# A change to a kernel

A Trainium2 kernel in Tile. Each change is traced through the code before it is run; then its result is given, and at the end why.

## The inputs

From the reference program:

~~~python
D_MODEL = 1024
BATCH = 1
SEQ = 1024
DEPTH = 1
GRID_W = 64
CTX_LEN = 256
N_DIR = 2
RET_HEADS = 4
RET_DK = 128
RET_DV = 128
RET_WIDTH = RET_HEADS * RET_DV
RET_CHUNK = 128
RWKV_HEADS = 8
RWKV_N = 64
RWKV_WIDTH = RWKV_HEADS * RWKV_N
DECAY_LORA = 32
AAA_LORA = 32
GATE_LORA = 96
D_FF = 2816
N_MOD = 9
ROPE_BASE = 10000.0
NORM_EPS = 1e-6
RET_GN_EPS = 1e-5
RWKV_GN_EPS = 64e-5
IN_SPLITS = (RET_WIDTH, 2 * RET_WIDTH, 3 * RET_WIDTH, 4 * RET_WIDTH,
             4 * RET_WIDTH + RWKV_WIDTH, 4 * RET_WIDTH + 2 * RWKV_WIDTH, 4 * RET_WIDTH + 3 * RWKV_WIDTH,
             4 * RET_WIDTH + 3 * RWKV_WIDTH + D_MODEL)
IN_WIDTH = 4 * RET_WIDTH + 3 * RWKV_WIDTH + 2 * D_MODEL
kernel_name = 'hybrid_retention_rwkv7_macaron_dit'
_first_inputs = setup_inputs
_narrow_inputs = setup_inputs
~~~

The reference program's inputs, by name, type and shape:

~~~text
x: float32 [1, 1024, 1024]
c: float32 [1, 1024]
ctx: float32 [1, 256, 1024]
c_ctx: float32 [1024]
w_mod: float32 [1, 1024, 9216]
b_mod: float32 [1, 9216]
g_ffn1: float32 [1, 1024]
ffn1_w_gate: float32 [1, 1024, 2816]
ffn1_w_up: float32 [1, 1024, 2816]
ffn1_w_down: float32 [1, 2816, 1024]
g_mix: float32 [1, 1024]
w_in: float32 [1, 1024, 5632]
ret_decay_logit: float32 [1, 2, 4]
w_ret_o: float32 [1, 512, 1024]
rwkv_mu_rkv: float32 [1, 3, 512]
rwkv_mu_x: float32 [1, 3, 1024]
rwkv_w0: float32 [1, 2, 512]
rwkv_w1: float32 [1, 2, 1024, 32]
rwkv_w2: float32 [1, 2, 32, 512]
rwkv_a0: float32 [1, 2, 512]
rwkv_a1: float32 [1, 2, 1024, 32]
rwkv_a2: float32 [1, 2, 32, 512]
rwkv_g1: float32 [1, 1024, 96]
rwkv_g2: float32 [1, 96, 512]
rwkv_k_k: float32 [1, 512]
rwkv_k_a: float32 [1, 512]
rwkv_r_k: float32 [1, 8, 64]
rwkv_ln_w: float32 [1, 512]
rwkv_ln_b: float32 [1, 512]
w_rwkv_o: float32 [1, 512, 1024]
w_out: float32 [1, 1024, 1024]
g_ffn2: float32 [1, 1024]
ffn2_w_gate: float32 [1, 1024, 2816]
ffn2_w_up: float32 [1, 1024, 2816]
ffn2_w_down: float32 [1, 2816, 1024]
g_final: float32 [1024]
~~~

## The kernel

This version passes the check below. Parts that the changes do not touch are left out, as marked.

~~~python
import math
from contextlib import ExitStack
import numpy as np
import concourse.bass as bass
import concourse.tile as tile
from concourse import mybir
from concourse.masks import make_identity
from concourse._compat import with_exitstack
F32 = mybir.dt.float32
F32R = mybir.dt.float32r
AF = mybir.ActivationFunctionType
ALU = mybir.AluOpType
PSUM = bass.MemoryType.PSUM
P = 128
D = 1024
KT = 8
TL = 1024
TC = 256
T = TL + TC
DFF = 2816
NF = DFF // P
EPS = 1e-6
GROUPS = ((0, 512, 0), (512, 512, 0), (1024, 256, 1))
class Kern:
    def __init__(self, tc, a):
        self.tc, self.nc, self.a = tc, tc.nc, a
    def rsqrt(self, pool, x, n, tag):
        nc, rows = self.nc, x.shape[0]
        s = pool.tile([rows, n], F32, tag=tag + "s", name=tag + "s")
        nc.scalar.activation(s, x, AF.Sqrt)
        y = pool.tile([rows, n], F32, tag=tag + "y", name=tag + "y")
        nc.vector.reciprocal(out=y, in_=s)
        t = pool.tile([rows, n], F32, tag=tag + "t", name=tag + "t")
        nc.vector.tensor_tensor(out=t, in0=y, in1=y, op=ALU.mult)
        nc.vector.tensor_tensor(out=t, in0=t, in1=x, op=ALU.mult)
        nc.vector.tensor_scalar(out=t, in0=t, scalar1=-0.5, scalar2=1.5, op0=ALU.mult, op1=ALU.add)
        nc.vector.tensor_tensor(out=y, in0=y, in1=t, op=ALU.mult)
        return y
    def wpools(self, ctx, nraw, nsplit, parts=1, **k):
        self.wraw = ctx.enter_context(self.tc.tile_pool(name="wraw", bufs=nraw, **k))
        self.wspl = ctx.enter_context(self.tc.tile_pool(name="wspl", bufs=nsplit, **k))
        self.parts = parts
    def unit(self, src, shape=1):
        nc = self.nc
        hi = self.wspl.tile([P, 1024], F32R, tag="whi", name="whi")
        lo = self.wspl.tile([P, 1024], F32R, tag="wlo", name="wlo")
        n, k = 1024 // self.parts, shape // self.parts
        for i in range(self.parts):
            raw = self.wraw.tile([P, n], F32, tag="wraw", name="wraw")
# ... lines 50 to 57 left out
    def cols(self, w, c0):
        return self.unit(w[:, c0:c0 + P].rearrange("(k p) c -> p k c", p=P), KT)
    def mm3(self, ps, w, ws, x, xs, start, stop, full=None):
        mm = self.nc.tensor.matmul
        xs = (full, xs) if full else xs
        mm(ps, w[0][:, ws], x[0][xs], start=start, stop=False)
        mm(ps, w[0][:, ws], x[1][xs], start=False, stop=False)
        mm(ps, w[1][:, ws], x[0][xs], start=False, stop=stop)
    def proj(self, ps, w, u, n):
        for k in range(KT):
            self.mm3(ps, w, slice(k * P, (k + 1) * P), u, (slice(None), k, slice(0, n)), k == 0, k == KT - 1)
    def bcast_rows(self, r, nb, pp, tag="nps"):
        rb = pp.tile([P, 512], F32, tag=tag, name="nrb")[:, :nb * P]
        for j in range(nb):
            self.nc.tensor.matmul(rb[:, j * P:(j + 1) * P], r[:, j:j + 1].to_broadcast([P, P]), self.ident, start=True, stop=True)
        return rb
    def inv_rms(self, ssq, nb, pool):
        ms = pool.tile([P, 4], F32, tag="nms", name="nms")[:, :nb]
        self.nc.vector.tensor_scalar(out=ms, in0=ssq, scalar1=1.0 / D, scalar2=EPS, op0=ALU.mult, op1=ALU.add)
        return self.rsqrt(pool, ms, nb, "nr%d" % nb)
    def sum_squares(self, h, c0, n, pool, pp, tag="nps"):
        nc = self.nc
        acc = pool.tile([P, 512], F32, tag="nacc", name="nacc")[:, :n]
        for k in range(KT):
            sq = acc if k == 0 else pool.tile([P, 512], F32, tag="nsq", name="nsq", bufs=2)[:, :n]
# ... lines 83 to 86 left out
        ps = pp.tile([P, 512], F32, tag=tag, name="nps")
# ... lines 88 to 90 left out
    def norm_rows(self, h, c0, n, pool, pp, tag="nps"):
        nb = n // P
        return self.bcast_rows(self.inv_rms(self.sum_squares(h, c0, n, pool, pp, tag), nb, pool), nb, pp, tag)
    def modulate(self, h, u, c0, n, rb, sc, sh, pool, nt=4):
        nc = self.nc
        for k in range(KT):
            t = pool.tile([P, 512], F32, tag="nt", name="nt", bufs=nt)[:, :n]
# ... lines 98 to 106 left out
    def columns(self, names, pool, pp, eng, tag):
        nc = self.nc
        rows = sum(n for _, n in names)
        t = pool.tile([P, P], F32, tag="vrow", name="vrow", bufs=1)
        r = 0
        for nm, n in names:
# ... lines 113 to 117 left out
        ps = pp.tile([P, 512], F32, tag="tp", name="vps")
        nc.tensor.transpose(ps[:, :rows], t[:rows, :], self.ident[:rows, :rows])
        v = self.keep.tile([P, rows], F32, tag=tag, name=tag)
        nc.vector.tensor_copy(out=v, in_=ps[:, :rows])
        r = 0
        for nm, n in names:
            self.vec[nm] = v[:, r:r + n]
            r += n
    def mod_first(self, pool, pm, pp, between):
        nc = self.nc
        ps = [pm.tile([P, 512], F32, tag="modr%d" % j, name="modr%d" % j) for j in range(4)]
        for k in range(KT):
            between(k)
            for i in range(2):
                w = pool.tile([P, 1024], F32, tag="modw", name="modw", bufs=16)
# ... lines 133 to 135 left out
        rows = [pool.tile([P, 1024], F32, tag="modw", name="modrow", bufs=16)[:2] for i in range(2)]
# ... lines 137 to 142 left out
        pt = pp.tile([P, 512], F32, tag="tp", name="modt")
# ... lines 144 to 146 left out
    def mod_out(self, ch, ps, nv):
        nc = self.nc
        out = []
        for v in range(nv):
            o = self.keep.tile([P, 8], F32, tag="mod%d_%d" % (ch, v), name="mod%d_%d" % (ch, v))
            nc.vector.tensor_tensor(out=o, in0=ps[:, v:v + 2 * 8:2], in1=self.vec["b_mod"][:, ch * 8:(ch + 1) * 8], op=ALU.add)
            out.append(o)
        return out
    def mod_dve(self, ch, nv, pool, pp, tag):
        nc = self.nc
        st = {}
        def piece(hf):
            if hf == 0:
                st["ps"] = pp.tile([P, 512], F32, tag=tag, name="modps")
            ps = st["ps"]
            acc = [pool.tile([P, 512], F32, tag="macc%d" % v, name="macc%d" % v, bufs=1) for v in range(nv)]
            c0 = ch * D + hf * 512
            for k in range(KT):
                w = pool.tile([P, 512], F32, tag="modw", name="modw")
# ... lines 166 to 179 left out
    def scale_of(self, g, m, name):
        o = self.keep.tile([P, 8], F32, tag=name, name=name)
        self.nc.vector.scalar_tensor_tensor(out=o, in0=m, scalar=1.0, in1=g, op0=ALU.add, op1=ALU.mult)
        return o
    def ffn(self, ctx, u, h, groups, wg, wu, wd, gates, G, extra=(), done=None, cut=512, two=False, **where):
        nc, tc = self.nc, self.tc
        hp = ctx.enter_context(tc.tile_pool(name="hid", bufs=G + 1, **where))
        tp = ctx.enter_context(tc.tile_pool(name="hidt", bufs=2, **where))
        pg = ctx.enter_context(tc.tile_pool(name="psgu", bufs=4, space=PSUM))
        pd = ctx.enter_context(tc.tile_pool(name="psd", bufs=3, space=PSUM))
        self.pg, self.pd = pg, pd
        extra = list(extra)
        def hidden(g_, u_, grp):
            c0, n, v = grp
            psg = pg.tile([P, 512], F32, tag="gu", name="psg")[:, :n]
            self.proj(psg, g_, u[c0], n)
            psu = pg.tile([P, 512], F32, tag="gu", name="psu")[:, :n]
            self.proj(psu, u_, u[c0], n)
            s = tp.tile([P, 512], F32, tag="sg", name="sg")[:, :n]
            nc.scalar.activation(s, psg, AF.Silu)
            nc.vector.tensor_tensor(out=s, in0=s, in1=psu, op=ALU.mult)
            hh = hp.tile([P, n], F32R, tag="hh%d" % c0, name="hh")
            nc.scalar.activation(hh, s, AF.Copy)
            hl = hp.tile([P, n], F32R, tag="hl%d" % c0, name="hl")
            nc.vector.tensor_tensor(out=hl, in0=s, in1=hh.bitcast(F32), op=ALU.subtract)
            return hh, hl
        def down(fs, grp, o=0, w=None):
            c0, n, v = grp
            w = w or n
            for m in range(KT):
                ps = pd.tile([P, 512], F32, tag="psd", name="psd")[:, :w]
                for i, (wd_, hid) in enumerate(fs):
                    self.mm3(ps, wd_, slice(m * P, (m + 1) * P), hid, slice(o, o + w), i == 0, i == len(fs) - 1, full=slice(None))
                hs = h[:, m, c0 + o:c0 + o + w]
                nc.vector.scalar_tensor_tensor(out=hs, in0=ps, scalar=gates()[v][:, m:m + 1], in1=hs, op0=ALU.mult, op1=ALU.add)
# ... lines 215 to 232 left out
        after = []
        def finish(grp, fs):
            c0, n, v = grp
            for o in range(0, n, cut):
                w = min(cut, n - o)
                down(fs, grp, o, w)
                if done:
                    after.append(lambda t=c0 + o, w=w: done(t, w))
# ... lines 241 to 255 left out
    def start(self, ctx, h, u):
        nc, tc, a = self.nc, self.tc, self.a
        sp = ctx.enter_context(tc.tile_pool(name="s0", bufs=2, side="right"))
        sm = ctx.enter_context(tc.tile_pool(name="s0w", bufs=1))
        pp = ctx.enter_context(tc.tile_pool(name="s0p", bufs=2, space=PSUM, side="right"))
        pm = ctx.enter_context(tc.tile_pool(name="s0m", bufs=1, space=PSUM))
        self.columns([("c", 8), ("c_ctx", 8)], sp, pp, nc.sync, "vecc")
        self.cs = self.keep.tile([P, KT, 2], F32, tag="cs", name="cs")
        nc.scalar.activation(self.cs[:, :, 0], self.vec["c"], AF.Silu)
        nc.scalar.activation(self.cs[:, :, 1], self.vec["c_ctx"], AF.Silu)
        ssq = {c0: sp.tile([P, 4], F32, tag="ssq%d" % c0, name="ssq", bufs=1)[:, :n // P] for c0, n, v in GROUPS}
        def tokens(c0, j):
            tb = c0 // P + j
            xt = sp.tile([P, D], F32, tag="xt", name="xt")
# ... lines 270 to 273 left out
            for half in range(2):
                ps = pp.tile([P, 512], F32, tag="tp", name="xps")
# ... lines 276 to 283 left out
        def rows(c0, n):
            return self.bcast_rows(self.inv_rms(ssq[c0], n // P, sp), n // P, pp)
        def between(k):
            if k % 2 == 0:
                tokens(0, k // 2)
            if k == 1:
                self.columns([("b_mod", 72), ("g_ffn1", 8), ("g_mix", 8), ("g_ffn2", 8), ("g_final", 8)], sp, pp, nc.scalar, "vec0")
# ... lines 291 to 299 left out
    def ffn1(self, ctx, h, u, done):
# ... lines 301 to 303 left out
        def pools(name, bufs):
            now[:] = [sx.enter_context(tc.tile_pool(name=name, bufs=bufs, side="right")), sx.enter_context(tc.tile_pool(name=name + "p", bufs=1, space=PSUM, side="right"))]
        def swap():
            sx.close()
            pools("n2", 1)
        pools("modp", 3)
        def gate1():
            for p in self.mod_dve(2, 2, *now, "mps"):
                p()
            for v in range(2):
                g = self.keep.tile([P, 8], F32, tag="g1_%d" % v, name="g1_%d" % v)
                nc.vector.tensor_scalar(out=g, in0=self.mods[2][v], scalar1=0.5, scalar2=None, op0=ALU.mult)
                gates.append(g)
        side = [gate1]
# ... lines 318 to 321 left out
LAT = ((0, 512), (512, 512))
ALL = ((0, 512), (512, 512), (1024, 256))
TURN = (ALL[0], ALL[2], ALL[1])
PADW = 1284
def pcol(c0):
    return c0 + 1 if c0 < TL else c0 + 3
class Mixer:
    def __init__(self, K, cst):
        self.K, self.nc, self.tc, self.a, self.cst = K, K.nc, K.tc, K.a, cst
        self.dram = {}
    def scratch(self, ctx):
        pool = ctx.enter_context(self.tc.tile_pool(name="dram", bufs=1, space=bass.MemoryType.DRAM))
        for nm, shape in (("h", [P, KT, TL]), ("r", [4, P, TL]), ("k", [4, P, T]), ("v", [4, P, T]), ("kk", [4, P, T]), ("wah", [P, T]), ("wal", [P, T]), ("na0", [4, P, T]), ("na1", [4, P, T]), ("td0", [4, P, T]), ("td1", [4, P, T]),
                          ("g", [4, P, TL]), ("q", [4, P, TL]), ("rk", [4, P, T]), ("rv", [4, P, T]), ("sg", [4, P, TL]),
                          ("gret", [KT, P, TL]), ("grw", [KT, P, TL])):
            self.dram[nm] = pool.tile(shape, F32, tag=nm, name="d_" + nm)
        for i in range(2):
            self.dram["u", i] = pool.tile([P, KT, T], F32, tag="u%d" % i, name="d_u%d" % i)
        for p in range(8):
            for nm, shape in (("bv", [4, P, P]), ("y", [P, 512]), ("rw", [4, P, P])):
                self.dram[nm, p] = pool.tile(shape, F32, tag=nm + str(p), name="d_" + nm + str(p))
    def split(self, hi, lo, src, eng=None):
        nc = self.nc
        nc.scalar.activation(hi, src, AF.Copy)
        (eng or nc.vector).tensor_tensor(out=lo, in0=src, in1=hi.bitcast(F32), op=ALU.subtract)
    def zero_pads(self, pad):
        nc = self.nc
        nc.gpsimd.memset(pad[:, 0:1], 0.0)
        nc.gpsimd.memset(pad[:, TL + 1:TL + 3], 0.0)
        nc.gpsimd.memset(pad[:, PADW - 1:PADW], 0.0)
    def lora(self, u, pool, pp, pk):
# ... lines 353 to 355 left out
        for part in range(2):
            ncol = P if part == 0 else 96
            groups = ALL if part == 0 else LAT
            raw = pool.tile([P, KT, P], F32, tag="lraw", name="lraw", bufs=1)[:, :, :ncol]
# ... lines 360 to 367 left out
            wb = pool.tile([P, KT, P], F32, tag="lwb", name="lwb", bufs=1)[:, :, :ncol]
# ... lines 369 to 372 left out
            wa = pool.tile([P, KT, P], F32, tag="lwa", name="lwa", bufs=1)[:, :, :ncol]
            nc.vector.scalar_tensor_tensor(out=wa, in0=wb, scalar=-2.0, in1=raw, op0=ALU.mult, op1=ALU.add)
            sp = []
            for w, nm in ((wa, "a"), (wb, "b")):
                hi = K.wspl.tile([P, KT, P], F32R, tag="whi", name="lhi")[:, :, :ncol]
                lo = K.wspl.tile([P, KT, P], F32R, tag="wlo", name="llo")[:, :, :ncol]
                self.split(hi, lo, w, nc.gpsimd)
                sp.append((hi, lo))
            def pr(ps, w, c0, n):
                for k in range(KT):
                    us = (slice(None), k, slice(0, n))
                    nc.tensor.matmul(ps, w[0][:, k], u[c0][0][us], start=k == 0, stop=False)
                    nc.tensor.matmul(ps, w[0][:, k], u[c0][1][us], start=False, stop=False)
                    nc.tensor.matmul(ps, w[1][:, k], u[c0][0][us], start=False, stop=k == KT - 1)
            if part == 0:
                w2 = self.lora_weights(pool)
            pad = pool.tile([P, PADW], F32, tag="pad", name="lpad")[:ncol]
            self.zero_pads(pad)
            for c0, n in groups:
                ps = pp.tile([P, 512], F32, tag="mm", name="lps")[:ncol, :n]
                pr(ps, sp[1], c0, n)
                nc.scalar.activation(pad[:, pcol(c0):pcol(c0) + n], ps, AF.Copy)
            if part:
                g2 = pool.tile([P, 512], F32, tag="lt", name="g2")[:96]
                nc.sync.dma_start(out=g2, in_=a["rwkv_g2"][0])
                g2h, g2l = (pool.tile([P, 512], F32R, tag="g2" + s, name="g2" + s, bufs=1)[:96] for s in "hl")
                self.split(g2h, g2l, g2)
            for c0, n in groups:
                ps = pp.tile([P, 512], F32, tag="mm", name="lps")[:ncol, :n]
                pr(ps, sp[0], c0, n)
                t = pool.tile([P, 512], F32, tag="lt", name="lt")[:ncol, :n]
# ... lines 404 to 406 left out
                if part == 0:
                    nc.scalar.activation(t[:64], t[:64], AF.Tanh)
                    th, tl = (pool.tile([P, 512], F32R, tag="lw" + s, name="lw" + s, bufs=1)[:, :n] for s in "hl")
# ... lines 410 to 415 left out
                th, tl = (pool.tile([P, 512], F32R, tag="lg" + s, name="lg" + s)[:96] for s in "hl")
                self.split(th, tl, t)
                def out(c0=c0, n=n, th=th, tl=tl):
                    for hp in range(4):
                        ps = pk.tile([P, 512], F32, tag="kk", name="gps")
                        hs = slice(hp * P, (hp + 1) * P)
                        for j, (x, y) in enumerate(((g2h, th), (g2h, tl), (g2l, th))):
                            nc.tensor.matmul(ps, x[:, hs], y, start=j == 0, stop=j == 2)
                        o = pool.tile([P, 512], F32, tag="lo", name="lo")
                        nc.scalar.activation(o, ps, AF.Copy)
                        nc.sync.dma_start(out=self.dram["g"][hp, :, c0:c0 + n], in_=o)
                late.append(out)
        return late
    def lora_weights(self, pool):
        nc, v = self.nc, self.K.vec
        w2 = pool.tile([96, 4, 512], F32R, tag="l2w", name="l2w", bufs=1)
        for q in range(4):
            src = self.a["rwkv_w2" if q < 2 else "rwkv_a2"][0, q % 2]
            raw = pool.tile([P, 512], F32, tag="lt", name="l2r")[:96]
# ... lines 435 to 438 left out
        self.hw0 = pool.tile([P, 16], F32, tag="hw0", name="hw0", bufs=1)
        for j, nm in enumerate(("rwkv_w0", "rwkv_a0")):
# ... lines 441 to 443 left out
    def lora_out(self, c0, n, w2, pool, pk):
        nc = self.nc
        st = {}
        def piece(q):
            if q == 0:
                st["x"] = pool.tile([96, 4, 512], F32R, tag="l2x", name="l2x", bufs=1)[:, :, :n]
# ... lines 450 to 453 left out
            for h0 in (0, 2):
                self.turns = self.turns[1:] + self.turns[:1]
                o = pool.tile([P, KT, P], F32, tag=self.turns[0], name="l2o", bufs=1).rearrange("p k c -> p (k c)").rearrange("p (h t) -> p h t", h=2)[:, :, :n]
                for j in range(2):
                    hp = h0 + j
                    ps = pk.tile([P, 512], F32, tag="l2", name="l2ps", bufs=2)[:, :n]
# ... lines 460 to 465 left out
    def rkv(self, u, pool, pp, pk):
        nc, K, a = self.nc, self.K, self.a
        mu = K.vec["rwkv_mu_rkv"]
        om = K.keep.tile([P, 12], F32, tag="om", name="om")
        nc.vector.tensor_scalar(out=om, in0=mu, scalar1=-1.0, scalar2=1.0, op0=ALU.mult, op1=ALU.add)
        hm = K.keep.tile([P, 12], F32, tag="hm", name="hm")
        nc.vector.tensor_scalar(out=hm, in0=mu, scalar1=0.5, scalar2=None, op0=ALU.mult)
        late = []
        def heads(j, nm, hps):
            groups = LAT if j == 0 else ALL
            ws = [K.cols(a["w_in"][0], 2048 + 512 * j + hp * P) for hp in hps]
            pads = [pool.tile([P, PADW], F32, tag="pad", name="rpad") for hp in hps]
            for pad in pads:
                self.zero_pads(pad)
            for c0, n in groups:
                for w, pad in zip(ws, pads):
                    ps = pp.tile([P, 512], F32, tag="mm", name="rps")[:, :n]
# ... lines 483 to 487 left out
            for hp, pad in zip(hps, pads):
                s = pool.tile([P, T], F32, tag="rs", name="rs", bufs=3)
# ... lines 490 to 502 left out
        for j, nm in ((2, "v"), (0, "r")):
# ... lines 504 to 507 left out
    def unit_keys(self, hp, k, pool, pp):
        nc, K = self.nc, self.K
        kc = K.vec["rwkv_k_k"][:, hp:hp + 1]
        for c0, n in ALL:
            ks = k[:, c0:c0 + n]
            sq, x, y = (pool.tile([P, 512], F32, tag="kk%d" % i, name="kk%d" % i, bufs=1)[:, :n] for i in range(3))
            nc.scalar.activation(sq, ks, AF.Square, scale=kc)
            ps = pp.tile([P, 512], F32, tag="kk", name="kkps")[:, :n]
# ... lines 516 to 525 left out
    def groups(self, which, u, here=False):
        for c0, n in which:
            for k in range(KT):
                for i in range(2):
                    if not here:
                        self.nc.sync.dma_start(out=u[i][:, k, :n].bitcast(F32), in_=self.dram["u", i][:, k, c0:c0 + n])
            yield c0, n, u
            here = False
    def block(self, u, n, col, pp):
        ps = pp.tile([P, 512], F32, tag="f", name="fps")[:, :n]
        self.K.proj(ps, self.K.cols(self.a["w_in"][0], col), u, n)
        return ps
    def qkvg(self, u, pool, pp):
        nc, a = self.nc, self.a
        for c0, n, u in self.groups(TURN, u, True):
            lat = c0 < TL
            if lat:
                cs = {}
                for k in ("cos", "sin"):
                    cs[k] = pool.tile([P, 512], F32, tag=k, name=k, bufs=1)
                    nc.sync.dma_start(out=cs[k], in_=a["cst_" + k][:, c0:c0 + n])
            for hd in range(4):
                for i, nm in enumerate(("q", "rk", "rv", "sg")):
# ... lines 549 to 551 left out
                    t = pool.tile([P, 512], F32, tag="gs", name="gs")[:, :n]
# ... lines 553 to 557 left out
                    if i < 2 and lat:
                        sw = pool.tile([P, 512], F32, tag="rsw", name="rsw", bufs=1)
# ... lines 560 to 566 left out
    def gates(self, u, pool, pp):
        for c0, n, u in self.groups(LAT[::-1], u, True):
            for m0, nm in ((3584, "gret"), (4608, "grw")):
                for m in range(8):
                    ps = self.block(u, n, m0 + m * P, pp)
                    g = pool.tile([P, 512], F32, tag="gs", name="gs")
                    self.nc.scalar.activation(g, ps, AF.Tanh, scale=0.5)
                    self.nc.sync.dma_start(out=self.dram[nm][m, :, c0:c0 + n], in_=g)
def host_consts():
# ... lines 576 to 593 left out
    for z in range(2):
        ta, tr = (t if z == 0 else 63 - t), t
        ja, jr = (j if z == 0 else 63 - j), j
        for e in range(2):
            A, R = slice(ab(e), ab(e) + 64), slice(64 - ab(e), 128 - ab(e))
# ... lines 599 to 602 left out
C = 64
def ab(c):
    return 0 if c % 2 else 64
CE = math.exp(-0.5)
PAIRS = ([8, 9] + list(range(8)), [9, 8] + list(range(7, -1, -1)))
class Rwkv(Mixer):
    def consts_b(self, keep):
        nc, K, a, cst = self.nc, self.K, self.a, self.cst
        v = K.vec
        self.ka2 = keep.tile([P, 8], F32, tag="ka2", name="ka2")
        nc.vector.tensor_scalar(out=self.ka2[:, 0:4], in0=v["rwkv_k_a"], scalar1=-1.0, scalar2=None, op0=ALU.mult)
        nc.vector.tensor_scalar(out=self.ka2[:, 4:8], in0=v["rwkv_k_a"], scalar1=-1.0, scalar2=1.0, op0=ALU.mult, op1=ALU.add)
        self.cc = keep.tile([P, 2], F32, tag="cc", name="cc")
        nc.vector.memset(self.cc[:, 0:1], -0.5 * CE)
        nc.vector.memset(self.cc[:, 1:2], 0.5 * CE)
        self.one = keep.tile([P, 8, 65], F32, tag="one", name="one")
        nc.vector.memset(self.one, 0.0)
        nc.vector.memset(self.one[:, :, 0:1], 1.0)
        self.S = [keep.tile([P, 4, P], F32, tag="S%d" % z, name="S%d" % z) for z in range(2)]
        for z in range(2):
            nc.vector.memset(self.S[z], 0.0)
    def prep(self, s, z, ring, tmp, pp):
        nc, K = self.nc, self.K
        TT = nc.vector.tensor_tensor
# ... lines 627 to 630 left out
        for nm in ("r", "k", "v", "kk")[0 if lat else 1:]:
            d[nm] = tmp.tile([P, 4, P], F32, tag="in_" + nm, name="in_" + nm)
            nc.sync.dma_start(out=d[nm], in_=self.dram[nm][:, :, t0:t0 + P].rearrange("h p t -> p h t"))
        w = tmp.tile([P, 8, 65], F32, tag="w", name="w", bufs=2)
        wi = tmp.tile([P, 8, 65], F32, tag="wi", name="wi", bufs=2)
        ta = tmp.tile([P, 4, P], F32, tag="ta", name="ta", bufs=2)
        m = tmp.tile([P, 4, P], F32, tag="m", name="m", bufs=2)
        for x, nm in ((m, "td"), (ta, "na")):
# ... lines 639 to 650 left out
        ar = ring.tile([P, 4, 4, C], F32, tag="ar", name="ar")
        bk = tmp.tile([P, 4, 4, C], F32, tag="bk", name="bk")
        pc = ring.tile([P, 8], F32, tag="pc", name="pc")
# ... lines 654 to 665 left out
        ar = ar.rearrange("p h f t -> p h (f t)").rearrange("p h (c x) -> p h c x", x=P)
        bk = bk.rearrange("p h f t -> p h (f t)").rearrange("p h (c x) -> p h c x", x=P)
        g = ring.tile([P, 2, 4, 2, P], F32, tag="g", name="g")
        for h0 in range(0, 4, 2):
            pss = [pp.tile([P, 2, 2, P], F32, tag="mm", name="gps") for h in range(2)]
# ... lines 671 to 676 left out
            for h in range(2):
                if lat:
                    TT(out=g[:, :, h0:h0 + 2, h].rearrange("p e j x -> p j e x"), in0=pss[h], in1=self.cst["msk"][:, z].unsqueeze(1).to_broadcast([P, 2, 2, P]), op=ALU.mult)
                else:
                    for e in range(2):
                        xs = slice(ab(e), ab(e) + C)
                        TT(out=g[:, e, h0:h0 + 2, h, xs], in0=pss[h][:, :, e, xs], in1=self.cst["msk"][:, z, e:e + 1, xs].to_broadcast([P, 2, C]), op=ALU.mult)
        if z == 0 and lat:
            x = d["r"]
            for hp in range(4):
                nc.vector.scalar_tensor_tensor(out=x[:, hp], in0=m[:, hp], scalar=K.vec["rwkv_r_k"][:, hp:hp + 1], in1=x[:, hp], op0=ALU.mult, op1=ALU.mult)
            ps = pp.tile([P, 4, P], F32, tag="mm", name="bops")
            for hp in range(4):
                nc.tensor.matmul(ps[:, hp], self.cst["blk"], x[:, hp], start=True, stop=True)
            TT(out=x, in0=d["v"], in1=ps, op=ALU.mult)
            nc.sync.dma_start(out=self.dram["bv", p].rearrange("h p t -> p h t"), in_=x)
        nc.gpsimd.tensor_tensor(out=bk.rearrange("p h c x -> p (h c) x"), in0=bk.rearrange("p h c x -> p (h c) x"), in1=pc.unsqueeze(2).to_broadcast([P, 8, P]), op=ALU.mult)
        bt = ring.tile([P, 4, 2, P], F32, tag="bt", name="bt")
        for h0 in range(0, 4, 2):
            ps = pp.tile([P, 2, 2, P], F32, tag="mm", name="btps")
# ... lines 697 to 700 left out
        wv = ring.tile([P, 4, 2, P], F32, tag="wv", name="wv")
        ps = pp.tile([P, 4, P], F32, tag="mm", name="vtps")
        for hp in range(4):
            nc.tensor.transpose(ps[:, hp], d["v"][:, hp], K.ident)
        for e in range(2):
            r = slice(64 * e, 64 * e + 64)
            nc.scalar.activation(wv[r, :, e], ps[r], AF.Copy)
        return {"p": p, "ar": ar, "g": g, "bt": bt, "wv": wv, "pc": pc}
    def inverse(self, g, eng, tmp):
        nc = self.nc
        d0, d1 = (self.scr.tile([2, 2, 8, 32, 32], F32, tag="scr%d" % i, name="scr%d" % i) for i in range(2))
        n = tmp.tile([P, 32, 32], F32, tag="invn", name="invn", bufs=2)
        x = tmp.tile([P, 8, 32], F32, tag="invx", name="invx", bufs=2)
        t = tmp.tile([P, 72], F32, tag="invt", name="invt", bufs=2)
# ... lines 715 to 732 left out
    def join(self, g, tmp, pq):
        nc, K = self.nc, self.K
        tt = tmp.tile([P, 8, 32], F32, tag="tt", name="tt")
        for e in range(2):
            of, os = ab(e), ab(e) + 32
            rf, rs = slice(of, of + 32), slice(os, os + 32)
            gb = lambda r, q, c: g[r, e, q // 2, q % 2, c]
            pst, psh, psx = (pq.tile([P, 8, 32], F32, tag="us", name=nm) for nm in ("tps", "hps", "xps"))
            for q in range(8):
                nc.tensor.matmul(pst[rf, q], gb(rf, q, rf), K.ident[rf, rf], start=True, stop=True, tile_position=(of, of))
            nc.scalar.activation(tt[rf], pst[rf], AF.Copy)
            for q in range(8):
                nc.tensor.matmul(psh[rs, q], gb(rf, q, rs), tt[rf, q], start=True, stop=True, tile_position=(of, os))
            nc.scalar.activation(tt[rs], psh[rs], AF.Copy)
            for q in range(8):
                nc.tensor.matmul(psx[rf, q], tt[rs, q], gb(rs, q, rs), start=True, stop=True, tile_position=(os, of))
            nc.vector.tensor_copy(out=g[rf, e, :, :, rs].rearrange("p a b t -> p (a b) t"), in_=psx[rf])
    def chain(self, un, z, y, first, last, tmp, ps_):
        nc = self.nc
        p, ar, g, bt, wv, pc = (un[k] for k in ("p", "ar", "g", "bt", "wv", "pc"))
        mm = nc.tensor.matmul
        hc = [slice(64 * h, 64 * h + 64) for h in range(2)]
        every = [(hp, h) for hp in range(4) for h in range(2)]
        lat, S = p < 8, self.S[z]
        f4 = lambda x: x.rearrange("p h v -> p (h v)")
        for e in (0, 1) if z == 0 else (1, 0):
            A, R = slice(ab(e), ab(e) + 64), slice(64 - ab(e), 128 - ab(e))
            q = ps_.tile([P, 4, P], F32, tag="q", name="q")
            qr, ac = (slice(0, P), slice(0, P)) if lat else (A, A)
            for hp in range(4):
                mm(q[qr, hp], ar[:, hp, e, ac], S[:, hp], start=hp == 0, stop=False)
            for hp, h in every:
                mm(q[A, hp, hc[h]], g[R, e, hp, h, A], wv[R, hp, e, hc[h]], start=False, stop=(hp, h) == (3, 1))
            qa = tmp.tile([P, 4, P], F32, tag="qa", name="qa")
            nc.scalar.activation(qa[A], q[A], AF.Copy)
            us = ps_.tile([P, 4, P], F32, tag="us", name="u")
            for hp, h in every:
                mm(us[A, hp, hc[h]], g[A, e, hp, h, A], qa[A, hp, hc[h]], start=True, stop=True)
            nc.scalar.activation(wv[A, :, e], us[A], AF.Copy)
            if not (last and e == 1 - z):
                st = us.rearrange("p h v -> p (h v)")[:, :256].rearrange("p (h v) -> p h v", h=4)
                for hp, h in every:
                    mm(st[hc[h], hp], bt[:, hp, e, hc[h]], wv[:, hp, e, hc[h]], start=True, stop=True)
                for h in range(2):
                    nc.gpsimd.tensor_tensor(out=S[hc[h], :, hc[h]], in0=S[hc[h], :, hc[h]], in1=pc[hc[h], e::2].unsqueeze(2).to_broadcast([64, 4, 64]), op=ALU.mult)
                for h in range(2):
                    nc.vector.tensor_tensor(out=S[hc[h], :, hc[h]], in0=S[hc[h], :, hc[h]], in1=st[hc[h]], op=ALU.add)
            if lat:
                for hp, h in every:
                    mm(q[R, hp, hc[h]], g[:, e, hp, h, R], wv[:, hp, e, hc[h]], start=False, stop=(hp, h) == (3, 1))
                if first:
                    nc.scalar.activation(y[R], f4(q[R]), AF.Copy)
                else:
                    nc.vector.tensor_tensor(out=y[R], in0=y[R], in1=f4(q[R]), op=ALU.add)
            yield
    def readout(self, p, y, tmp, pp):
        nc, K = self.nc, self.K
        t0 = p * P
        b3 = [P, 8, 64]
        y3 = y.rearrange("p (h v) -> p h v", v=64)
        mu = tmp.tile([P, 8], F32, tag="ymu", name="ymu")
        nc.vector.tensor_reduce(out=mu, in_=y3, axis=mybir.AxisListType.X, op=ALU.add)
        nc.vector.tensor_scalar(out=mu, in0=mu, scalar1=1.0 / 64, scalar2=None, op0=ALU.mult)
        nc.vector.tensor_tensor(out=y3, in0=y3, in1=mu.unsqueeze(2).to_broadcast(b3), op=ALU.subtract)
        sq = tmp.tile(b3, F32, tag="ysq", name="ysq", bufs=2)
        nc.scalar.activation(sq, y3, AF.Square)
        var = tmp.tile([P, 8], F32, tag="yvar", name="yvar")
        nc.vector.tensor_reduce(out=var, in_=sq, axis=mybir.AxisListType.X, op=ALU.add)
        nc.vector.tensor_scalar(out=var, in0=var, scalar1=1.0 / 64, scalar2=64e-5, op0=ALU.mult, op1=ALU.add)
        rs = K.rsqrt(tmp, var, 8, "yr")
        nc.vector.tensor_tensor(out=y3, in0=y3, in1=rs.unsqueeze(2).to_broadcast(b3), op=ALU.mult)
        ps = pp.tile([P, 4, P], F32, tag="us", name="ytps")
        for hp in range(4):
            nc.tensor.transpose(ps[:, hp], y[:, hp * P:(hp + 1) * P], K.ident)
        o = sq.rearrange("p a b -> p (a b)").rearrange("p (a b) -> p a b", a=4)
        for hp in range(4):
            nc.vector.tensor_scalar(out=o[:, hp], in0=ps[:, hp], scalar1=K.vec["rwkv_ln_w"][:, hp:hp + 1], scalar2=K.vec["rwkv_ln_b"][:, hp:hp + 1], op0=ALU.mult, op1=ALU.add)
        x = y.rearrange("p (h t) -> p h t", h=4)
        for src, op in ((self.dram["bv", p], ALU.add), (self.dram["g"][:, :, t0:t0 + P], ALU.mult)):
            nc.sync.dma_start(out=x, in_=src.rearrange("h p t -> p h t"))
            nc.gpsimd.tensor_tensor(out=o, in0=o, in1=x, op=op)
        nc.sync.dma_start(out=self.dram["rw", p].rearrange("h p t -> p h t"), in_=o)
    def recurrences(self, ctx):
        nc, tc = self.nc, self.tc
        pool = lambda nm, bufs, **k: ctx.enter_context(tc.tile_pool(name=nm, bufs=bufs, **k))
        tmp, ring, ct = pool("btmp", 1), pool("bring", 4), pool("bct", 2)
        self.scr = pool("bscr", 2, space=bass.MemoryType.DRAM)
        pp, pc = pool("bpp", 2, space=PSUM, side="right"), pool("bpc", 2, space=PSUM)
        items = [(s, z) for s in range(10) for z in range(2)]
        un, seen = {}, set()
        def ready(i):
            s, z = items[i]
            un[i] = self.prep(s, z, ring, tmp, pp)
            self.inverse(un[i]["g"], nc.vector, tmp)
        for i in range(3):
            ready(i)
        late, joined = [], set()
        def join(i):
            if i in un and i not in joined:
                joined.add(i)
                self.join(un[i]["g"], tmp, pc)
        for s in range(10):
            old, ys, late, runs = late, [], [], []
            for z in range(2):
                u = un[2 * s + z]
                p, y = u["p"], None
                if p < 8:
                    y = ct.tile([P, 512], F32, tag="y", name="y", bufs=3)
                    if p in seen:
                        nc.sync.dma_start(out=y, in_=self.dram["y", p])
                    ys.append((p, y))
                runs.append(self.chain(u, z, y, p not in seen, s == 9, ct, pc))
                join(2 * s + z)
                next(runs[z])
            for p, y in old:
                self.readout(p, y, ct, pc)
            for z, x in enumerate(runs):
                next(x)
                if z == 0:
                    join(2 * s + 2)
            for p, y in ys:
                if p in seen:
                    late.append((p, y))
                else:
                    nc.sync.dma_start(out=self.dram["y", p], in_=y)
                    seen.add(p)
            for i in (2 * s + 3, 2 * s + 4):
                if i < 20:
                    ready(i)
            join(2 * s + 3)
        for p, y in late:
            self.readout(p, y, ct, pc)
    def fill(self, u, pf):
        rpool = lambda ctx, nm, bufs: ctx.enter_context(self.tc.tile_pool(name=nm, bufs=bufs, side="right"))
        for f in (self.qkvg, self.gates):
            with ExitStack() as s1:
                self.K.wpools(s1, 2, 2, 2, side="right")
                f(u, rpool(s1, f.__name__, 2), pf)
    def retentions(self, ctx, ro, pp):
        rt = ctx.enter_context(self.tc.tile_pool(name="rtmp", bufs=1, side="right"))
        self.gammas(rt)
        cst = {}
        for k in ("dqe", "dif", "tri"):
            cst[k] = rt.tile(list(self.a["cst_" + k].shape), F32, tag="c_" + k, name="c_" + k)
            self.nc.scalar.dma_start(out=cst[k], in_=self.a["cst_" + k])
        steps = [self.retention(hd, ro, cst, rt, pp) for hd in range(4)]
        for i in (0, 0, 1, 0, 1, 0, 2, 1, 2, 1, 3, 2, 3, 2, 3, 3):
            next(steps[i], None)
    def gammas(self, keep):
        nc, a = self.nc, self.a
        x = keep.tile([P, 8], F32, tag="gx", name="gx")
        nc.scalar.dma_start(out=x, in_=a["ret_decay_logit"][0].rearrange("z h -> (z h)").unsqueeze(0).to_broadcast([P, 8]))
        t = [keep.tile([P, 8], F32, tag="gt%d" % i, name="gt%d" % i) for i in range(5)]
        nc.vector.scalar_tensor_tensor(out=t[0], in0=x, scalar=-1.0, in1=x, op0=ALU.mult, op1=ALU.min)
        nc.scalar.activation(t[0], t[0], AF.Exp)
        nc.vector.tensor_scalar(out=t[1], in0=t[0], scalar1=1.0, scalar2=None, op0=ALU.add)
        nc.scalar.activation(t[2], t[1], AF.Ln)
        nc.vector.tensor_scalar(out=t[1], in0=t[1], scalar1=-1.0, scalar2=None, op0=ALU.add)
        nc.vector.tensor_scalar(out=t[3], in0=t[1], scalar1=0.0, scalar2=None, op0=ALU.is_equal)
        nc.vector.tensor_tensor(out=t[2], in0=t[2], in1=t[3], op=ALU.add)
        nc.vector.tensor_tensor(out=t[1], in0=t[1], in1=t[3], op=ALU.add)
        nc.vector.reciprocal(out=t[4], in_=t[1])
        nc.vector.tensor_tensor(out=t[2], in0=t[2], in1=t[4], op=ALU.mult)
        nc.vector.tensor_tensor(out=t[2], in0=t[2], in1=t[0], op=ALU.mult)
        lg = keep.tile([P, 8], F32, tag="lg", name="lg")
        nc.vector.scalar_tensor_tensor(out=lg, in0=x, scalar=0.0, in1=t[2], op0=ALU.min, op1=ALU.subtract)
        self.dchunk = keep.tile([P, 8], F32, tag="dchunk", name="dchunk")
        nc.scalar.activation(self.dchunk, lg, AF.Exp, scale=128.0)
        ks = 128 ** -0.5
        idx = keep.tile(list(a["cst_idx"].shape), F32, tag="c_idx", name="c_idx")
        nc.scalar.dma_start(out=idx, in_=a["cst_idx"])
        self.dk = keep.tile([P, 8], F32, tag="dk", name="dk")
        for z in range(2):
            nc.scalar.activation(self.dk[:, 4 * z:4 * z + 4], lg[:, 4 * z:4 * z + 4], AF.Exp, scale=idx[:, z:z + 1])
        nc.vector.tensor_scalar(out=self.dk, in0=self.dk, scalar1=ks, scalar2=None, op0=ALU.mult)
        self.lg = lg
    def masks(self, hd, keep, cst):
        nc, lg = self.nc, self.lg
        dq = []
        for z in range(2):
            d = keep.tile([P, P], F32, tag="dq%d" % z, name="dq%d" % z)
            nc.scalar.activation(d, cst["dqe"][:, z], AF.Exp, scale=lg[:, 4 * z + hd:4 * z + hd + 1])
            dq.append(d)
        ms = [keep.tile([P, P], F32, tag="gm%d" % z, name="gm%d" % z) for z in range(2)]
        for z in range(2):
            nc.scalar.activation(ms[z], cst["dif"][:, z], AF.Exp, scale=lg[:, 4 * z + hd:4 * z + hd + 1])
            nc.vector.scalar_tensor_tensor(out=ms[z], in0=ms[z], scalar=128 ** -0.5, in1=cst["tri"][:, z], op0=ALU.mult, op1=ALU.mult)
        nc.vector.tensor_tensor(out=ms[0], in0=ms[0], in1=ms[1], op=ALU.add)
        return dq, ms[0]
    def retention(self, hd, ro, cst, pool, pp):
        nc, K = self.nc, self.K
        four = lambda nm: pp.tile([P, 4, P], F32, tag="f", name=nm)
        q = pool.tile([P, TL], F32, tag="rq", name="rq")
        k = pool.tile([P, T], F32, tag="rk", name="rk")
        vt = pool.tile([P, 10, P], F32, tag="rkt", name="rvt", bufs=2)
        nc.sync.dma_start(out=vt, in_=self.dram["rv"][hd].rearrange("p (b t) -> p b t", t=P))
        for x, nm in ((k, "rk"), (q, "q")):
            nc.sync.dma_start(out=x, in_=self.dram[nm][hd])
        blocks = [(b0, min(4, 10 - b0)) for b0 in range(0, 10, 4)]
        vh = pool.tile([P, 10, P], F32, tag="rv", name="rv", bufs=2)
        for b0, nb in blocks:
            ps = four("vps")
            for j in range(nb):
                nc.tensor.transpose(ps[:, j], vt[:, b0 + j], K.ident)
            nc.scalar.activation(vh[:, b0:b0 + nb], ps[:, :nb], AF.Copy)
        kt = [pool.tile([P, 10, P], F32, tag="rkt", name="rkt", bufs=2) for z in range(2)]
        for b0, nb in blocks:
# ... lines 940 to 942 left out
            for z in range(2):
                nc.scalar.activation(kt[z][:, b0:b0 + nb], ps[:, :nb], AF.Copy, scale=self.dk[:, 4 * z + hd:4 * z + hd + 1])
        yield
        st = [pool.tile([P, 8, P], F32, tag="rst%d" % z, name="rst%d" % z) for z in range(2)]
        for z, seq in enumerate(([8, 9] + list(range(7)), [9, 8] + list(range(7, 0, -1)))):
            cur = None
            for s0 in range(0, 9, 4):
                ps = four("stps")
                for j, c in enumerate(seq[s0:s0 + 4]):
                    nc.tensor.matmul(ps[:, j], kt[z][:, c], vh[:, c], start=True, stop=True)
                for j in range(min(4, 9 - s0)):
                    s = s0 + j
                    if s == 0:
                        dst = pool.tile([P, P], F32, tag="rs0", name="rs0")
                        nc.vector.tensor_copy(out=dst, in_=ps[:, j])
                    else:
                        dst = st[z][:, (s - 1) if z == 0 else (8 - s)]
                        nc.vector.scalar_tensor_tensor(out=dst, in0=cur, scalar=self.dchunk[:, 4 * z + hd:4 * z + hd + 1], in1=ps[:, j], op0=ALU.mult, op1=ALU.add)
                    cur = dst
        dq, gm = self.masks(hd, pool, cst)
        q4 = lambda c0: q[:, c0 * P:(c0 + 4) * P].rearrange("p (c t) -> p c t", t=P)
        pm = {}
        for c0 in (0, 4):
# ... lines 966 to 968 left out
            pm[c0] = pool.tile([P, 4, P], F32, tag="rpm", name="rpm", bufs=2)
            nc.vector.tensor_tensor(out=pm[c0], in0=ps, in1=gm.unsqueeze(1).to_broadcast([P, 4, P]), op=ALU.mult)
        yield
        yt = pool.tile([P, 8, P], F32, tag="ryt", name="ryt")
        mv = pool.tile([P, 8, 2], F32, tag="rmv", name="rmv")
        for c0 in (0, 4):
            qd = [pool.tile([P, 4, P], F32, tag="rqd%d" % z, name="rqd", bufs=1) for z in range(2)]
# ... lines 976 to 978 left out
            for j in range(4):
                for z in range(2):
                    nc.tensor.matmul(py[:, j], qd[z][:, j], st[z][:, c0 + j], start=z == 0, stop=False)
                nc.tensor.matmul(py[:, j], pm[c0][:, j], vh[:, c0 + j], start=False, stop=True)
            nc.scalar.activation(yt[:, c0:c0 + 4], py, AF.Copy)
            for c in range(c0, c0 + 4):
                bs = pool.tile([P, 6], F32, tag="rbs", name="rbs", bufs=2)
# ... lines 986 to 988 left out
        sg = pool.tile([P, TL], F32, tag="rsg", name="rsg")
        nc.sync.dma_start(out=sg, in_=self.dram["sg"][hd])
        ve = pool.tile([P, 8], F32, tag="rve", name="rve")
        nc.vector.tensor_scalar(out=ve, in0=mv[:, :, 1], scalar1=1e-5, scalar2=None, op0=ALU.add)
        rs = K.rsqrt(pool, ve, 8, "rr")
        nc.vector.tensor_scalar(out=rs, in0=rs, scalar1=0.5, scalar2=None, op0=ALU.mult)
        for c0 in (0, 4):
# ... lines 996 to 1001 left out
            nc.vector.tensor_tensor(out=sg[:, cs], in0=sg[:, cs], in1=ps.rearrange("p c t -> p (c t)"), op=ALU.mult)
            self.split(ro[0][:, hd, cs], ro[1][:, hd, cs], sg[:, cs])
class Rest(Rwkv):
    def heads(self, big, nm):
        return big.tile([P, 4, TL], F32R, tag="h", name=nm + "h"), big.tile([P, 4, TL], F32R, tag="l", name=nm + "l")
    def heads_in(self, x, pool):
        for c0, n in LAT:
            for k in range(4):
                t = pool.tile([P, 512], F32, tag="t0", name="t0")
                for j in range(4):
                    self.nc.sync.dma_start(out=t[:, j * P:(j + 1) * P], in_=self.dram["rw", c0 // P + j][k])
                self.split(x[0][:, k, c0:c0 + n], x[1][:, k, c0:c0 + n], t)
    def heads_out(self, x, wo, gate, pool, pp, out):
        nc, K = self.nc, self.K
        for m in range(KT):
            if m % 2 == 0:
                w = K.unit(self.a[wo][0][:, m * P:(m + 2) * P].rearrange("(k p) c -> p k c", p=P), 4)
            for c0, n in LAT:
                gt = pool.tile([P, 512], F32, tag="gt", name=gate)
                nc.sync.dma_start(out=gt, in_=self.dram[gate][m, :, c0:c0 + n])
                ps = pp.tile([P, 512], F32, tag="mm", name="rwps")
                for k in range(4):
# ... lines 1024 to 1026 left out
    def merge_rwkv(self, h, big, pool, pp):
        def out(m, c0, n, gt, ps):
            self.nc.vector.scalar_tensor_tensor(out=h[:, m, c0:c0 + n], in0=gt, scalar=1.0, in1=ps, op0=ALU.add, op1=ALU.mult)
        x = self.heads(big, "rw")
        self.heads_in(x, pool)
        self.heads_out(x, "w_rwkv_o", "grw", pool, pp, out)
    def merge_ret(self, x, h, u, pool, pp):
        nc = self.nc
        def out(m, c0, n, gt, ps):
            nc.vector.scalar_tensor_tensor(out=gt, in0=gt, scalar=1.0, in1=ps, op0=ALU.add, op1=ALU.mult)
            nc.vector.tensor_tensor(out=gt, in0=gt, in1=h[:, m, c0:c0 + n], op=ALU.add)
            hi, lo = (x[:, m] for x in u[c0])
            nc.scalar.activation(hi, gt, AF.Copy, scale=0.5)
            nc.vector.scalar_tensor_tensor(out=lo, in0=gt, scalar=0.5, in1=hi.bitcast(F32), op0=ALU.mult, op1=ALU.subtract)
        self.heads_out(x, "w_ret_o", "gret", pool, pp, out)
    def residual(self, u, h, pp, done):
        nc, K = self.nc, self.K
        for ms in ((0, 1), (2, 3, 4), (5, 6, 7)):
            ws = [(m, K.cols(self.a["w_out"][0], m * P)) for m in ms]
            for c0, n in LAT:
                for m, w in ws:
                    hs = h[:, m, c0:c0 + n]
                    nc.sync.dma_start(out=hs, in_=self.dram["h"][:, m, c0:c0 + n])
                    ps = pp.tile([P, 512], F32, tag="mm", name="ops")
                    K.proj(ps, w, u[c0], n)
# ... lines 1052 to 1054 left out
    def final(self, h, out, c0, n, pool, pn, pp, gf):
# ... lines 1056 to 1058 left out
        for b in range(nb):
            o = pool.tile([P, 2, 512], F32, tag="o", name="o", bufs=2)
            t0 = c0 + b * P
            for half in range(2):
                ps = pp.tile([P, 512], F32, tag="gu", name="fps")
# ... lines 1064 to 1068 left out
def tile_kernel(ctx, tc, a, out):
    nc = tc.nc
    K = Kern(tc, a)
    K.mods, K.vec = {}, {}
    M = Rest(K, {})
    M.scratch(ctx)
    K.keep = ctx.enter_context(tc.tile_pool(name="keep", bufs=1))
    K.ident = K.keep.tile([P, P], F32, tag="ident", name="ident")
    make_identity(nc, K.ident)
    K.ones = K.keep.tile([P, 2], F32, tag="ones", name="ones")
    nc.vector.memset(K.ones, 1.0)
    def consts(names, pool):
        for k in names:
            t = pool.tile(list(a["cst_" + k].shape), F32, tag="c_" + k, name="c_" + k)
            nc.scalar.dma_start(out=t, in_=a["cst_" + k])
            M.cst[k] = t
    right = lambda ctx, nm: ctx.enter_context(tc.tile_pool(name=nm, bufs=1, side="right"))
    left = lambda ctx, nm, bufs=1: ctx.enter_context(tc.tile_pool(name=nm, bufs=bufs))
    banks = lambda ctx, nm, bufs, **k: ctx.enter_context(tc.tile_pool(name=nm, bufs=bufs, space=PSUM, **k))
    hl = lambda pool, c0, n, t="": (pool.tile([P, KT, n], F32R, tag="uh" + t, name="uh"), pool.tile([P, KT, n], F32R, tag="ul" + t, name="ul"))
# ... lines 1089 to 1094 left out
    h = right(s2, "h").tile([P, KT, T], F32, tag="h", name="h")
# ... lines 1096 to 1105 left out
        def rest(sc=K.sc2):
            K.modulate(h, u[c0], c0, n, rb, sc, K.mods[3][v], pool, 4)
            for i in range(2):
                nc.sync.dma_start(out=M.dram["u", i][:, :, c0:c0 + n], in_=u[c0][i].bitcast(F32))
# ... lines 1110 to 1116 left out
        pp, pk = banks(s, "app", 4), banks(s, "apk", 2)
# ... lines 1118 to 1131 left out
    ro = M.heads(left(s2, "cro"), "ro")
    with ExitStack() as s:
        M.retentions(s, ro, banks(s, "rp", 4, side="right"))
    pp = banks(s1, "cpp", 4)
    pool = right(rs, "u")
    u = {c0: hl(pool, c0, n, str(c0)) for c0, n in LAT}
    h = right(rs, "h").tile([P, KT, TL], F32, tag="h", name="h")
    K.wpools(sw, 2, 3, side="right")
# ... lines 1140 to 1149 left out
    g2 = K.keep.tile([P, 8], F32, tag="g2", name="g2")
# ... lines 1151 to 1156 left out
    with ExitStack() as s:
        fp, pn = left(s, "ftmp"), banks(s, "fpp", 1)
        gf = fp.tile([P, D], F32, tag="gf", name="gf")
# ... lines 1160 to 1164 left out
_INS = ["x", "c", "ctx", "c_ctx", "w_mod", "b_mod", "g_ffn1", "ffn1_w_gate", "ffn1_w_up", "ffn1_w_down", "g_mix", "w_in",
# ... lines 1166 to 1168 left out
def kernel(**inputs):
# ... lines 1170 to 1181 left out
    for n, v in arrays.items():
        args[n[3:-5]] = nc.dram_tensor(n, v.shape, _mybir.dt.from_np(v.dtype), kind="ExternalInput").ap()
    out = nc.dram_tensor("out_0_dram", (1, TL, D), F32, kind="ExternalOutput").ap()
# ... lines 1185 to 1189 left out
~~~

## The check

Each version is built for the chip and then run in the instruction-level simulator with its race detector on. The run must end, and the outputs must be finite and agree with the reference within bounds. A version can fail by a data race, a semaphore race, a deadlock, NaN or inf, wrong values, a read of memory that it has not written, or a refusal by the build. The simulator fills memory that was never written with NaN and refuses most reads of bytes that still belong to an earlier tile. Tile gives a tile its slot at its first write; tiles of one tag take their slots in the order in which the code first writes them, while other ready work may be reordered; a deadlock over slots is found when the kernel is built.

## Change 1, to the kernel above

~~~diff
--- before.py
+++ after.py
@@ -837,19 +837,19 @@
                 u = un[2 * s + z]
                 p, y = u["p"], None
                 if p < 8:
-                    y = ct.tile([P, 512], F32, tag="y", name="y", bufs=3)
+                    y = ct.tile([P, 512], F32, tag="y", name="y", bufs=2)
                     if p in seen:
                         nc.sync.dma_start(out=y, in_=self.dram["y", p])
                     ys.append((p, y))
                 runs.append(self.chain(u, z, y, p not in seen, s == 9, ct, pc))
                 join(2 * s + z)
                 next(runs[z])
-            for p, y in old:
-                self.readout(p, y, ct, pc)
             for z, x in enumerate(runs):
                 next(x)
                 if z == 0:
                     join(2 * s + 2)
+            for p, y in old:
+                self.readout(p, y, ct, pc)
             for p, y in ys:
                 if p in seen:
                     late.append((p, y))
@@ -869,13 +869,13 @@
                 self.K.wpools(s1, 2, 2, 2, side="right")
                 f(u, rpool(s1, f.__name__, 2), pf)
     def retentions(self, ctx, ro, pp):
-        rt = ctx.enter_context(self.tc.tile_pool(name="rtmp", bufs=1, side="right"))
+        rt, rl = (ctx.enter_context(self.tc.tile_pool(name=nm, bufs=1, side="right")) for nm in ("rtmp", "rload"))
         self.gammas(rt)
         cst = {}
         for k in ("dqe", "dif", "tri"):
             cst[k] = rt.tile(list(self.a["cst_" + k].shape), F32, tag="c_" + k, name="c_" + k)
             self.nc.scalar.dma_start(out=cst[k], in_=self.a["cst_" + k])
-        steps = [self.retention(hd, ro, cst, rt, pp) for hd in range(4)]
+        steps = [self.retention(hd, ro, cst, rt, rl, pp) for hd in range(4)]
         for i in (0, 0, 1, 0, 1, 0, 2, 1, 2, 1, 3, 2, 3, 2, 3, 3):
             next(steps[i], None)
     def gammas(self, keep):
@@ -919,23 +919,23 @@
             nc.vector.scalar_tensor_tensor(out=ms[z], in0=ms[z], scalar=128 ** -0.5, in1=cst["tri"][:, z], op0=ALU.mult, op1=ALU.mult)
         nc.vector.tensor_tensor(out=ms[0], in0=ms[0], in1=ms[1], op=ALU.add)
         return dq, ms[0]
-    def retention(self, hd, ro, cst, pool, pp):
+    def retention(self, hd, ro, cst, pool, load, pp):
         nc, K = self.nc, self.K
         four = lambda nm: pp.tile([P, 4, P], F32, tag="f", name=nm)
         q = pool.tile([P, TL], F32, tag="rq", name="rq")
-        k = pool.tile([P, T], F32, tag="rk", name="rk")
-        vt = pool.tile([P, 10, P], F32, tag="rkt", name="rvt", bufs=2)
+        vt = load.tile([P, 10, P], F32, tag="rkt", name="rvt", bufs=2)
+        k = load.tile([P, T], F32, tag="rk", name="rk")
         nc.sync.dma_start(out=vt, in_=self.dram["rv"][hd].rearrange("p (b t) -> p b t", t=P))
         for x, nm in ((k, "rk"), (q, "q")):
             nc.sync.dma_start(out=x, in_=self.dram[nm][hd])
         blocks = [(b0, min(4, 10 - b0)) for b0 in range(0, 10, 4)]
-        vh = pool.tile([P, 10, P], F32, tag="rv", name="rv", bufs=2)
+        vh = load.tile([P, 10, P], F32, tag="rv", name="rv", bufs=2)
         for b0, nb in blocks:
             ps = four("vps")
             for j in range(nb):
                 nc.tensor.transpose(ps[:, j], vt[:, b0 + j], K.ident)
             nc.scalar.activation(vh[:, b0:b0 + nb], ps[:, :nb], AF.Copy)
-        kt = [pool.tile([P, 10, P], F32, tag="rkt", name="rkt", bufs=2) for z in range(2)]
+        kt = [load.tile([P, 10, P], F32, tag="rkt", name="rkt", bufs=2) for z in range(2)]
         for b0, nb in blocks:
             ps = four("ktps")
             for j in range(nb):
~~~

### Trace

1. Hunks, in order.
 - `recurrences`: SBUF tag "y" in pool `ct` goes from `bufs=3` to `bufs=2`. The loop `for p, y in old: self.readout(p, y, ct, pc)` moves from before the `next(x)` loop to after it. This touches tag "y", PSUM tags "q" and "us" of `pc` (`pool("bpc", 2, space=PSUM)`, two slots each) and the `ct` scratch tags.
 - `retentions`: a second SBUF pool "rload" (`bufs=1`, right) is opened, and `rl` is passed to `retention`.
 - `retention`: tags "rkt" (`bufs=2`), "rk" and "rv" (`bufs=2`) move from `pool` to `load`, and `vt` is declared before `k`. Shapes and indices are unchanged.

2. Which iterations hold "y"? `PAIRS` is `[8, 9, 0..7]` for z=0 and `[9, 8, 7..0]` for z=1. Steps s=0 and s=1 have p of 8 or 9, so no y is made. The later pairs are s=2: (0,7), s=3: (1,6), s=4: (2,5), s=5: (3,4), s=6: (4,3), s=7: (5,2), s=8: (6,1), s=9: (7,0). For s=2 to 5, p is not in `seen`, so y is stored by `nc.sync.dma_start(out=self.dram["y", p], in_=y)` and `late` stays empty. From s=6 on, both p are in `seen`, and both tiles go to `late`.

3. First trips, s=2 to 5: do two slots suffice? `old` is empty. Each y is first written by the activation `nc.scalar.activation(y[R], f4(q[R]), AF.Copy)`. Its last access is the store, which needs only the second halves of the same step. At s=3 the new pair waits for the stores of s=2, and those wait for nothing later. This closes.

4. s=6: the loads of y for p=4 and p=3 need the slots of s=5, freed by the s=5 stores. `old` is still empty here, since `late` of s=5 is empty. Both y tiles of s=6 then occupy both slots and are placed in `late`. Their last accesses are in `readout`, which now runs in s=7. This step closes with both slots full.

5. s=7, in code order. For z=0, y(5) is allocated and first written by `nc.sync.dma_start(out=y, in_=self.dram["y", p])`. Both slots belong to y(4) and y(3), so this DMA waits for a release. The same holds for y(2) at z=1. The releases come after the last accesses in `readout(4)` and `readout(3)`: the DMA into `x = y.rearrange(...)` and the GpSimd operation that reads x. These readouts stand later in the code, but do not read the new y tiles. Question: can they be taken early, so that the loads are only delayed?

6. What does `readout` need? After the normalisation of y it has `ps = pp.tile([P, 4, P], F32, tag="us", name="ytps")` with `pp` equal to `pc`, written by `nc.tensor.transpose(ps[:, hp], ...)`. Then `o` is made from `ps`, and only afterwards is x loaded into y's bytes and read. So the release of y(4) depends on the write of "ytps", a tile of tag "us". Tiles of a tag are first written in code order, so "ytps" comes after every earlier "us" tile, including those of the second halves of both chains of s=7, and those of `join(16)` between them.

7. What does the second half's "us" tile need? In `chain`: `mm(us[A, hp, hc[h]], g[A, e, hp, h, A], qa[A, hp, hc[h]], ...)`, where `qa` is copied from `q[A]`, and q is a new tile of tag "q". Each chain half allocates one q: q0 for z=0 first half, q1 for z=1 first half, q2 for z=0 second half. Tag "q" has two slots, so q2 needs q0 or q1 released.

8. What releases q0? p=5 is in `seen`, so `first` is False, and the last reader of q0 is `nc.vector.tensor_tensor(out=y[R], in0=y[R], in1=f4(q[R]), op=ALU.add)`. It reads y(5), which is loaded by the DMA of step 5. q1 is released likewise by the addition to y(2), whose load also waits for a "y" slot. Before these additions the first halves run freely: their q and "us" tiles do not read y, so the blockage is exactly here.

9. The cycle, with its links:
 - load of y(5) waits for y(4) or y(3) to be released;
 - that release waits for `readout`, hence for "ytps" in tag "us";
 - "ytps" waits for its turn behind the second-half "us" tile of z=0;
 - that tile waits for `qa` from q2;
 - q2 waits for q0 or q1;
 - both wait for the additions to y(5) and y(2), hence for the two loads.
 Each link is a slot, a data dependency or the order of a tag, so reordering other ready work does not break it. Could the second half avoid "us"? No: `us = ps_.tile(...)` is made on every trip of the `e` loop.

10. Does the older order lack this cycle? There, y(5) took the third slot, and the readouts stood before the second halves. "ytps" followed only first-half "us" tiles, which do not need the new y, so y(2) got its slot after the first readout. Both halves of the change matter: two slots make the first load wait, and the moved readouts place "ytps" behind the second halves. At s=7 `join(14)` and `join(15)` had been done at s=6, and do not alter the order.

11. Retention hunks. "rkt" takes `vt`, then the two `kt`, per head; the second `kt` waits for the transposes that read `vt`, which are written earlier in the same step. `vt` and `k` have different tags, so swapping their declarations changes no first-write order: `nc.sync.dma_start(out=vt, ...)` already preceded the load of k. "rk", "rkt" and "rv" leave "rtmp" with the same counts and sizes, so bytes are conserved. Every moved tile is still written by its own DMA or activation before it is read: `k` by the `(k, "rk")` load, `vh` by the Copy. The left-out `retention` lines lie after these writes. Nothing fails there.

12. Forecast: the build should find no slot for the y load of s=7 and report a deadlock. This holds on every schedule, and no other fault competes with it.

Verdict before the run: it deadlocks (chance of passing: 3 in 100).

### Result

The version deadlocked.

~~~text
DeadlockException: Deadlock detected!
Tile y_15228 (needed by I-15229, InstDMACopy from kernel.py::842) is waiting for a slot of tag 'y' (without tag= or offset=, a tile's tag is its name) of pool 'bct' (bufs=2); all of that tag's slots are held by y_14573, y_14621.
Tile in_kk_16270 (needed by I-16271, InstDMACopy from kernel.py::633) is waiting for a slot of tag 'in_kk' (without tag= or offset=, a tile's tag is its name) of pool 'btmp' (bufs=1); all of that tag's slots are held by in_kk_15716.
Tile pc_15732 (needed by I-15733, InstTensorCopy from kernel.py::654) is waiting for a slot of tag 'pc' (without tag= or offset=, a tile's tag is its name) of pool 'bring' (bufs=4); all of that tag's slots are held by pc_14356, pc_14844, pc_15011, pc_15565.
Tile ar_15730 (needed by I-15734, InstTensorTensor from kernel.py::656) is waiting for a slot of tag 'ar' (without tag= or offset=, a tile's tag is its name) of pool 'bring' (bufs=4); all of that tag's slots are held by ar_14354, ar_14842, ar_15009, ar_15563.
Tile in_r_16264 (needed by I-16265, InstDMACopy from kernel.py::633) is waiting for a slot of tag 'in_r' (without tag= or offset=, a tile's tag is its name) of pool 'btmp' (bufs=1); all of that tag's slots are held by in_r_15710.
Tile bk_16285 (needed by I-16295, InstTensorTensor from kernel.py::663) is waiting for a slot of tag 'bk' (without tag= or offset=, a tile's tag is its name) of pool 'btmp' (bufs=1); all of that tag's slots are held by bk_15731.
Tile in_v_16268 (needed by I-16269, InstDMACopy from kernel.py::633) is waiting for a slot of tag 'in_v' (without tag= or offset=, a tile's tag is its name) of pool 'btmp' (bufs=1); all of that tag's slots are held by in_v_15714.
Tile q_15324 (needed by I-15325, InstMatmult from kernel.py::763) is waiting for a slot of tag 'q' (without tag= or offset=, a tile's tag is its name) of pool 'bpc' (bufs=2); all of that tag's slots are held by q_15230, q_15278.
[cut]
~~~

## Trying a fix

Step 9's cycle: y_15228 (I-15229, line 842) finds tag 'y' held by y_14573 and y_14621; q_15324 waits on q_15230 and q_15278. The `bufs=2` line sets it off; one more slot keeps the moved readouts. The prep waits follow; the message is cut.

~~~diff
--- before.py
+++ after.py
@@ -838,5 +838,5 @@
                 p, y = u["p"], None
                 if p < 8:
-                    y = ct.tile([P, 512], F32, tag="y", name="y", bufs=2)
+                    y = ct.tile([P, 512], F32, tag="y", name="y", bufs=3)
                     if p in seen:
                         nc.sync.dma_start(out=y, in_=self.dram["y", p])
~~~

At s=7, y(5) takes the third slot, its addition frees q0, then q2 serves both second halves in turn. "ytps" follows and `readout(4)` frees y(2)'s slot; s=8 and s=9 repeat this. Pool `bct` returns to its earlier, fitting size. The risk is that y(2) and q1 stay held past the second halves, and that the retention pools, built later, hide another fault; neither shows a cycle. Chance of passing: 88 in 100.

The patched version passed the check.

The run confirms that three 'y' slots suffice with the readouts moved; the patched version was not run on a chip. The patch cures the fault for the check and gives up the lower slot count, 2 KiB per partition. The retention hunks passed with the rest; no run tested them alone. In the forecast, "q2 serves both second halves in turn" is wrong: q2 serves z=0, and z=1 gets its own tile in a freed slot.

## Why change 1 failed

The rule that decides the case comes with the check: tiles of one tag are first written in code order. "ytps" therefore cannot pass the second-half "us" tiles. Before the change, a third 'y' slot took y(5), and `readout(4)` stood before the second halves, so it could free a slot for y(2) without them.

On a chip. The build stops while the instructions are being ordered, so no program exists and nothing reaches a chip.

The trace in hindsight. The forecast of a deadlock was right. Steps 5 to 9 decided it, and the message confirms two holders for the 'y' wait and two for the 'q' wait. Recounted, `PAIRS` gives (4,3) at s=6 and (5,2) at s=7, and join(14) and join(15) come before s=7. The patched version supports step 10 on the slot count: with three slots the moved readouts pass. The other half, two slots with the readouts in their older place, rests on the code alone, since no run shown here tried it. Step 11 found nothing wrong in retention, and the patched version leaves those hunks as the change made them.

To carry over. When a change lowers a tag's bufs or moves the consumer that frees its slots past other work, list which tiles hold the slots and follow the consumer's own tiles in shared tags, such as "us" here, to see whether they queue behind work that needs the slot.
